# A change to a kernel

A Trainium2 kernel in raw Bass. Each change is traced through the code before it is run; then its result is given, and at the end why.

## The inputs

From the reference program:

~~~python
D_MODEL = 1024
BATCH = 1
SEQ = 256
DEPTH = 2
HEAD_DIM = 64
POOL_WIDTH = D_MODEL // 4
POOL_WINDOWS = (2, 4, 8, 16)
N_POOL_GROUPS = len(POOL_WINDOWS)
POOL_GROUP_DIM = POOL_WIDTH // N_POOL_GROUPS
CONV_WIDTH = (3 * D_MODEL) // 8
CONV_KERNEL = 31
SGU_WIDTH = D_MODEL - POOL_WIDTH - CONV_WIDTH
SGU_HEADS = SGU_WIDTH // HEAD_DIM
CHUNK = 128
D_MIX = POOL_WIDTH + CONV_WIDTH + SGU_WIDTH
D_IN = POOL_WIDTH + 2 * CONV_WIDTH + 2 * SGU_WIDTH
D_FF = ((8 * D_MODEL // 3 + 127) // 128) * 128
N_EXPERTS = 8
TOP_K = 2
D_FF_EXPERT = 7 * D_MODEL // 2
N_MOD = 6
EPS = 1e-6
CTX_LEN = 256
GRID_W = 64
HG_WIDTH = D_MODEL // 2
HG_DIM = 128
HG_HEADS = HG_WIDTH // HG_DIM
CHUNK_2 = 64
DA_WIDTH = D_MODEL // 4
DA_HEADS = 4
DA_V = DA_WIDTH // DA_HEADS
DA_QK = DA_V // 2
DA_QK_WIDTH = DA_HEADS * 2 * DA_QK
Q_BLOCK = 128
ROPE_THETA = 10000.0
ROPE_AXIS_DIM = DA_QK // 2
FT_WIDTH = D_MODEL // 4
FT_GROUPS = 4
MIX_WIDTH = HG_WIDTH + DA_WIDTH + FT_WIDTH
def setup_inputs(seed=0):
    out = dict(first_inputs(seed))
    for name, value in second_inputs(seed + 1).items():
        if name != "x":
            out[name + "_2"] = value
    return out
def setup_inputs(seed=0):
    import zlib
    import numpy as np
    out = dict(_drawn_inputs(seed))
    spreads = {}
    factors = {'conv_b': 5.903,
     'conv_ln_b': 4.011,
     'router_b': 4.011,
     'norm_g_2': 3.037,
     'hg_lb_logits_2': 8.0,
     'hg_onorm_2': 8.0,
     'da_subln_2': 8.0}
    for name, (base, spread) in spreads.items():
        noise = np.random.default_rng([zlib.crc32(name.encode()), seed]).standard_normal(out[name].shape)
        drawn = base * np.exp(spread * noise) if base else spread * noise
        out[name] = __import__('jax').numpy.asarray(drawn.astype(out[name].dtype))
    for name, factor in factors.items():
        out[name] = (out[name] * factor).astype(out[name].dtype)
    return out
~~~

## The kernel

This version passes the check below. Parts that the changes do not touch are left out, as marked.

~~~python
import math
from contextlib import ExitStack
import numpy as np
import concourse.bass as bass
from concourse import mybir
ALU = mybir.AluOpType
ACT = mybir.ActivationFunctionType
F32 = mybir.dt.float32
U8 = mybir.dt.uint8
I32 = mybir.dt.int32
AX_X = mybir.AxisListType.X
P = 128
D = 1024
KC = D // P
SEQ = 256
# ... lines 16 to 30 left out
HG = 512
HEADS = 4
LEVELS = 7
STRIP = 32
STRIP_LEVEL = 2
# ... lines 36 to 38 left out
class Count:
    def __init__(self):
        self.n, self.k, self.per, self.it = {}, {}, {}, None
    def up(self, sem, by=1):
        s = id(sem)
        if self.it is None:
            self.n[s] = self.n.get(s, 0) + by
            return self.n[s]
        assert s in self.per, sem
        self.k[s] = self.k.get(s, 0) + by
        return self.it * self.per[s] + (self.n.get(s, 0) + self.k[s])
    def at(self, sem):
        s = id(sem)
        now = self.n.get(s, 0) + self.k.get(s, 0)
        return now if self.it is None else self.it * self.per[s] + now
    def begin(self, it, *per):
        self.it, self.per, self.k = it, {id(s): n for s, n in per}, {}
    def end(self, passes):
        for s, n in self.per.items():
            assert self.k.get(s, 0) == n, (self.k.get(s, 0), n)
            self.n[s] = self.n.get(s, 0) + n * passes
        self.it, self.per, self.k = None, {}, {}
# ... lines 61 to 86 left out
LAST_READ = {}
for _r in range(ROUNDS):
    for _k in range(KC):
        for _q, (_bh, _, _, _) in enumerate(strips_of(_r)):
            LAST_READ[gu_slot(_bh, _k)] = (_r, _k, _q)
LAST_READ = {at: n for n, at in LAST_READ.items()}
def shape_constants():
# ... lines 94 to 97 left out
    masks = np.zeros((P, 2, LEVELS - STRIP_LEVEL, STRIP), np.uint8)
    for lv in range(STRIP_LEVEL, LEVELS):
# ... lines 100 to 103 left out
        masks[:, 0, lv - STRIP_LEVEL] = np.take_along_axis(forward, same_strip, 1)
        masks[:, 1, lv - STRIP_LEVEL] = np.take_along_axis(backward, same_strip, 1)
    eye = np.take_along_axis(ident, same_strip, 1)
    band = np.zeros((SEQ, 4, SEQ), np.float32)
    for g, w in enumerate(POOL_WINDOWS):
# ... lines 109 to 137 left out
def program(nc, a, out, stages):
    ctx = ExitStack()
    with ctx:
        def sb(name, shape, dt=F32):
            return ctx.enter_context(nc.sbuf_tensor("sb_" + name, shape, dt))
        def sem(name):
            return ctx.enter_context(nc.semaphore(name))
# ... lines 145 to 154 left out
        mask_words = sb("mask_words", [P, 2 * (LEVELS - STRIP_LEVEL) * STRIP // 4], I32)
        masks = mask_words[:, :].bitcast(U8).rearrange("p (d l t) -> p d l t", d=2, l=LEVELS - STRIP_LEVEL)
# ... lines 157 to 168 left out
        free_marks = sb("free_marks", [1, 16])
# ... lines 170 to 233 left out
        kd_tok = view(0, 2, HG)
        block_prod = view(1024, 2, HG)
        scores = view(2048, 2, 2, HG)
        f_tok = view(4096, 4, 2, HG)
        qT_of = {2: view(8192, HEADS, 4 * P), 3: view(8192, HEADS, TX * P)}
        v_tok = view(10240, 4, HG)
        dvft = view(12288, 4, 512)
        g_tok = view(14336, 4, HG)
        xn_flat = xn[:, :, :].rearrange("p s n -> p (s n)")
        gate_flat = gate_bc[:, :, :].rearrange("p s n -> p (s n)")
        o_tok = part(hT_flat, 0, 4, HG)
        q_dec = part(hT_flat, 2048, 2, 2, HG)
        state = part(mix_flat, 1024, 2, HEADS, P)
        dqk = part(mix_flat, 0, 4, 512)
        bounds = view(14336, 2, 2, HG)
        bound_tmp = view(11264, 2, HG)
        one_less_bound = view(9216, 2, HG)
        dqkT = part(xn_flat, 0, 4, 512)
        f_T = part(xn_flat, 0, 2, HG)
        o_square = part(xn_flat, 1024, 2, HG)
# ... lines 254 to 257 left out
        k_dec = part(gate_flat, 0, 2, 2, HG)
# ... lines 259 to 313 left out
        silu_done = sem("silu_done")
        hb_done = sem("hb_done")
# ... lines 316 to 377 left out
        SGU_BANK = (4, 5, 2)
        LOGIT, TOP, EQ1, CUM, SEL1, EQ2, SEL2, SEL, DIFF, EXPD, W1, W2, COMB, POS = range(14)
        loaded = {}
        final_gain = gate_bc[:, 1, :]
        params2_in = sem("params2_in")
        bounds_exp_in = sem("bounds_exp_in")
        bounds_exp = sem("bounds_exp")
        lam_in = sem("lam_in")
        lam_exp = sem("lam_exp")
        in_copied = sem("in_copied")
        forget_ready = sem("forget_ready")
        roped = sem("roped")
        dqk_turned = sem("dqk_turned")
        dqkT_ready = sem("dqkT_ready")
        attn_scores = sem("attn_scores")
        attn_max = sem("attn_max")
        attn_exp = sem("attn_exp")
        attn_w = sem("attn_w")
        attn_wT = sem("attn_wT")
        attn_wT_sb = sem("attn_wT_sb")
        attn_o = sem("attn_o")
        attn_o_sb = sem("attn_o_sb")
        head_ss = sem("head_ss")
        out_normed = sem("out_normed")
        out_turned = sem("out_turned")
        out_copied = sem("out_copied")
        gates_turned = [sem(f"gates_turned{d}") for d in range(2)]
        gates_T = [sem(f"gates_T{d}") for d in range(2)]
        gates_used = [sem(f"gates_used{d}") for d in range(2)]
# ... lines 407 to 412 stand in the diff
        state_ps = [sem(f"state_ps{d}") for d in range(2)]
        state_done = [sem(f"state_done{d}") for d in range(2)]
        scan_o = [sem(f"scan_o{d}") for d in range(2)]
        o_added = [sem(f"o_added{d}") for d in range(2)]
        SCAN = [(2, 3), (3, 2), (0, 1), (1, 0)]
        LAST = 3
        FIRST = {2: 0, 3: 1, 0: 0, 1: 1}
        MX, NMX, DEN, RDEN, LAM, HS = 24, 26, 28, 30, 32, 36
        def out_bank(L, n, t):
            return (4, 0, 2, 6)[t] + n if L >= 2 and T_OUT[L] == 4 else (4, 6)[t] + n if L >= 2 else (2, 6)[t] + n
        def down_bank(T, n, t):
            return ((4, 5, 0, 1), (2, 3, 4, 5))[n][t] if T == 4 else 2 + 2 * n + t
        def o_bank(d):
            return psum[:, d, :]
        def turn_bank(d):
# ... lines 428 to 433 stand in the diff
            return sum(2 * T_OUT[m] for m in stages if m < L) + (TX if L >= 2 else 0)
        block = ctx.enter_context(nc.Block())
        ada = [a["ada_w"][l].rearrange("(p k) n -> p k n", k=KC) for l in range(2)] + \
              [a["w_mod_2"][l].rearrange("(p k) n -> p k n", k=KC) for l in range(2)]
        w_in1 = [a["w_in"][l].rearrange("(k p) n -> p k n", p=P) for l in range(2)]
        w_out1 = [a["w_out"][l].rearrange("(k p) n -> p k n", p=P) for l in range(2)]
        w_in2 = [a["w_in_2"][l].rearrange("(k p) n -> p k n", p=P) for l in range(2)]
        w_out2 = [a["w_out_2"][l].rearrange("(k p) n -> p k n", p=P) for l in range(2)]
        ffn_gate = a["ffn_w_gate"][0].rearrange("(k p) n -> p k n", p=P)
        ffn_up = a["ffn_w_up"][0].rearrange("(k p) n -> p k n", p=P)
        ffn_down = a["ffn_w_down"][0].rearrange("(k p) n -> p k n", p=P)
        ffn2_in = [a["w_ffn_in_2"][l].rearrange("(k p) n -> p k n", p=P) for l in range(2)]
        ffn2_down = [a["w_ffn_out_2"][l].rearrange("(k p) n -> p k n", p=P) for l in range(2)]
        moe_gate = a["moe_w_gate"][0].rearrange("e (k p) n -> e p k n", p=P)
        moe_up = a["moe_w_up"][0].rearrange("e (k p) n -> e p k n", p=P)
        moe_down = a["moe_w_down"][0].rearrange("e (k p) n -> e p k n", p=P)
        C1_COLS = [(256, 384), (640, 384), (0, 256), (1408, 384), (1024, 384)]
        C2_COLS = [2560, 3072, 1536, 2048, 512, 0, 1024]
        DOWN = [(n, kb) for n in range(2) for kb in range(3)]
        T_IN = [2, 2, 4, 4]
        T_OUT = [2, 2, 4, 2]
        slot_k1024 = [w.rearrange("p k n -> p (k n)").rearrange("p (k n) -> p k n", n=D)
                      for w in [r[:, :, :] for r in ring] + moe_ring[SLOTS:]]
        slot_k2048 = [r[:, :, :].rearrange("p k n -> p (k n)").rearrange("p (k n) -> p k n", n=2048) for r in ring]
        slot_gu = [w.rearrange("p k (h n) -> p k h n", h=2) for w in slot_k1024]
        @block.sync
        def _(sp):
            c = Count()
            L = 0
            def const(dst, src, sem=late_in):
                sp.dma_start(dst, src).then_inc(sem, 16)
                loaded[id(sem)] = loaded.get(id(sem), 0) + 16
            def claim(j, it=0, step=0):
                frd = freed_of(L)[j]
                sp.wait_ge(frd, it + (c.at(frd) + step + 1))
# ... lines 469 to 488 left out
            def ffn(gate, up, down):
# ... lines 490 to 497 left out
                for s, (n, kb) in enumerate(DOWN):
                    plain(down[:, kb * 8:min(kb * 8 + 8, FFC), n * 512:(n + 1) * 512])
                    mods(with_down[s])
            def moe(batch):
                def expert(e):
                    for s in range(21):
# ... lines 504 to 507 left out
                        if s < 14:
                            u, half = divmod(s, 2)
                            for h, w in enumerate((moe_gate, moe_up)):
# ... lines 511 to 531 left out
            for n, name in enumerate(("c", "c_2", "c_ctx_2")):
# ... lines 533 to 547 left out
            def late_consts():
# ... lines 549 to 551 left out
                for l in range(2):
                    for n, name in enumerate(("sgu_ln_g", "sgu_ln_b")):
                        const(sgu_ln[:, 2 * l + n, :], a[name][l:l + 1, :].to_broadcast((P, SGU_W)))
# ... lines 555 to 559 left out
                const(final_gain, a["final_norm_g"].rearrange("(o n) -> o n", o=1).to_broadcast((P, D)))
# ... lines 561 to 565 left out
            for L in stages:
                if L < 2:
                    for s, (lo, w) in enumerate(C1_COLS):
# ... lines 569 to 575 left out
                else:
                    l = L - 2
                    for j, lo in enumerate(C2_COLS[:SLOTS]):
# ... lines 579 to 582 left out
                    for dst, src in ((dft_tok, a["k_dft_tok"].rearrange("(t p) n -> p t n", p=P)),
                                     (dft_ch, a["k_dft_ch"]),
                                     (onorm, a["hg_onorm_2"][l:l + 1, :].to_broadcast((P, P))),
                                     (subln, a["da_subln_2"][l:l + 1, :].to_broadcast((P, 64))),
                                     (lam4, a["da_lambda_2"][l:l + 1].rearrange("o n d -> o (n d)").to_broadcast((P, P)))):
                        sp.dma_start(dst, src).then_inc(params2_in, 16)
                    if l:
                        src = a["hg_lb_logits_2"].rearrange("(o d) l n -> o (d l n)", o=1).to_broadcast((P, 4 * HG))
# ... lines 591 to 610 left out
        def banks(lo, n=1):
# ... lines 612 to 615 left out
        def _(pe):
            c = Count()
# ... lines 618 to 625 left out
            def transpose(dst, src, n=P):
                return pe.transpose(dst, src, ident[0:n, 0:n])
# ... lines 628 to 705 left out
            def mixer1(L):
# ... lines 707 to 731 left out
                for n in range(TX * CC):
                    t, j = n // CC, n % CC
                    dst = psum[:, SGU_BANK[n // 2], (n % 2) * SEQ:(n % 2 + 1) * SEQ]
                    pe.matmul(dst, v_n[:, t, j * P:(j + 1) * P],
                              sgu_wT[:, 2 * j:2 * j + 2, :].rearrange("p h q -> p (h q)"), start=True, stop=False)
                    lo = (L * SGU_HEADS + 2 * j) * P
                    mm = pe.matmul(dst, ones[0:1, :], sgu_bias[0:1, lo:lo + 2 * P], start=False, stop=True)
# ... lines 739 to 750 left out
            def out_proj(L):
                j = [take(L), take(L)]
                for t in range(T_OUT[L]):
                    for n in range(2):
# ... lines 755 to 764 left out
                        if t == T_OUT[L] - 1:
                            owed.append(freed_of(L)[j[n]])
                tile_in()
            def mixer2(L):
                W = T_OUT[L]
                units = [(t, h) for t in range(W) for h in range(HEADS)]
# ... lines 771 to 793 left out
                def values(u):
# ... lines 795 to 799 left out
                    for n, kt in enumerate(kts):
# ... lines 801 to 810 left out
                def tile(j, t, turned=None):
                    dst = tile_bank()
                    for k in range(KC):
                        mm = pe.matmul(dst, hT[:, k, t * P:(t + 1) * P], ring[j][:, k, :],
# ... lines 815 to 822 left out
                def fourier(half, n):
                    dst = tile_bank()
                    s, lo = n // 2, 256 + (n % 2) * P
                    for t in range(TX):
                        if half:
                            mm = pe.matmul(dst[:, 0:SEQ], dft_ch[:, t, :], fu[:, t * SEQ:(t + 1) * SEQ],
                                           start=(t == 0), stop=(t == TX - 1))
                        else:
                            mm = pe.matmul(dst, dvft[:, 2 * s + t, lo:lo + P], dft_tok[:, t, :],
# ... lines 832 to 834 left out
                for n, (b, t) in enumerate(FIRST_TILES[L]):
# ... lines 836 to 864 left out
                for h in range(HEADS):
                    dst = tile_bank()[:, 0:W * P]
                    for k in range(KC):
                        mm = pe.matmul(dst, ring[j][:, k, h * P:(h + 1) * P], hT[:, k, 0:W * P],
# ... lines 869 to 875 left out
                for t in range(W):
# ... lines 877 to 883 left out
                for t in range(W):
# ... lines 885 to 891 left out
                def turn_gates(n):
                    for d, t in enumerate(SCAN[n]):
                        if n:
                            pe.wait_ge(gates_T[d], c.up(gates_T[d]))
                        if n >= 2:
                            pe.wait_ge(state_done[d], c.up(state_done[d]))
                        for h in range(HEADS):
                            tr = transpose(turn_bank(d)[:, h * P:(h + 1) * P], f_tok[:, t, d, h * P:(h + 1) * P])
                        tr.then_inc(gates_turned[d], 1)
                def near(d, dst, k, q):
                    for h in range(HEADS):
                        for b in range(4):
                            at = slice(h * P + STRIP * b, h * P + STRIP * (b + 1))
                            mm = pe.matmul(dst[STRIP * b:STRIP * (b + 1), h * STRIP:(h + 1) * STRIP], k[:, at], q(at),
                                           start=True, stop=True)
                    return mm
                def level(n, d, lv):
                    t = SCAN[n][d]
                    dst, k, q = level_bank(d, lv), k_dec[:, n % 2, d, :], q_dec[:, n % 2, d, :]
                    pe.wait_ge(level_qk[d], c.up(level_qk[d]))
                    if lv == LEVELS - 1:
                        if n and SCAN[n - 1][d] < W:
                            pe.wait_ge(far_scores[d], c.up(far_scores[d], 3))
                        near(d, dst[:, HEADS * STRIP:], k, lambda at: qT[:, at.start // P, t * P + at.start % P:t * P + at.start % P + STRIP])
                    if lv >= STRIP_LEVEL:
                        mm = near(d, dst, k, lambda at: q[:, at])
                    else:
                        m = P >> (lv + 1)
                        for h in range(HEADS):
                            for b in range(1 << lv):
                                key = 2 * m * b + m * d
                                query = 2 * m * b + m * (1 - d)
                                mm = pe.matmul(dst[key:key + m, h * m:(h + 1) * m], k[:, h * P + key:h * P + key + m],
                                               q[:, h * P + query:h * P + query + m], start=True, stop=True)
                    mm.then_inc(level_ps[d], 1)
                def turn_keys(n, d, decayed):
                    pe.wait_ge(gates_T[d], c.at(gates_T[d]) + 1)
                    pe.wait_ge(level_qk[d], decayed)
                    for h in range(HEADS):
                        tr = transpose(turn_bank(d)[:, h * P:(h + 1) * P], k_dec[:, n % 2, d, h * P:(h + 1) * P])
                    tr.then_inc(kd_turned[d], 1)
                def new_state(n, d):
                    t = SCAN[n][d]
                    pe.wait_ge(kd_ready[d], c.up(kd_ready[d]))
                    for h in range(HEADS):
                        mm = pe.matmul(turn_bank(d)[:, h * P:(h + 1) * P], kd_tok[:, d, h * P:(h + 1) * P],
                                       v_tok[:, t, h * P:(h + 1) * P], start=True, stop=True)
                    mm.then_inc(state_ps[d], 1)
                def outputs(n, d):
                    t = SCAN[n][d]
                    if n == LAST:
# ... lines 943 to 949 stand in the diff
                        at = slice(h * P, (h + 1) * P)
                        if n:
                            pe.matmul(o_bank(d)[:, at], q_dec[:, n % 2, d, at], state[:, d, h, :], start=True, stop=False)
                        mm = pe.matmul(o_bank(d)[:, at], scores[:, n % 2, d, at], v_tok[:, t, at], start=(n == 0), stop=True)
                    mm.then_inc(scan_o[d], 1)
                if L == 3:
                    pe.wait_ge(forget_ready, c.up(forget_ready, 8))
                turn_gates(0)
                for n, step in enumerate(SCAN):
                    decayed = [c.up(sem) if n else 0 for sem in level_qk]
                    for lv in reversed(range(LEVELS)):
                        for d in range(2):
                            if step[d] < W:
                                level(n, d, lv)
                        for d in range(2):
                            if n and lv == 6:
                                turn_keys(n - 1, d, decayed[d])
                            if n and lv == 5:
                                new_state(n - 1, d)
                            if n and lv == 4 - d:
                                if SCAN[n - 1][d] < W:
                                    outputs(n - 1, d)
                                else:
                                    c.up(level_put[d], LEVELS - 1)
                        if n < LAST and lv == 1:
                            turn_gates(n + 1)
                for d in range(2):
                    c.up(gates_T[d])
                    outputs(LAST, d)
                for s in range(W // 2):
# ... lines 980 to 982 left out
                for t in range(W):
# ... lines 984 to 986 left out
                    for h in range(HEADS):
# ... lines 988 to 990 left out
                pe.wait_ge(gate_ready, c.up(gate_ready, W // 2))
            def ffn(L, T):
# ... lines 993 to 1006 left out
                for n, (b, t) in enumerate(cover_tiles(T)):
# ... lines 1008 to 1022 left out
                for b in range(len(js), 11):
                    j = take(L)
                    for cc in range(2):
# ... lines 1026 to 1031 left out
                        for half, dst in enumerate(ff_banks(u, T)):
                            lo = half * GU + cc * P
                            for k in range(KC):
                                mm = pe.matmul(dst, ring[j][:, k, lo:lo + P], hT[:, k, 0:T * P],
# ... lines 1036 to 1041 left out
                        if n == 0:
                            pe.wait_ge(hb_done, hidden + 4)
                            for at, (first, t) in enumerate(cover_tiles(T)):
# ... lines 1045 to 1061 left out
                gated = T_OUT[L]
                for s, (n, kb) in enumerate(DOWN):
# ... lines 1064 to 1124 left out
            def scatter(done=scattered):
                if done is scattered:
# ... lines 1127 to 1130 left out
                for t in range(TX):
# ... lines 1132 to 1136 left out
                    mm.then_inc(done, 1)
            def moe(batch):
# ... lines 1139 to 1141 left out
                def expert(first=False, last=False):
# ... lines 1143 to 1147 left out
                    def gate_up(r):
                        for k in range(KC):
                            for q, (bh, g, lo, w) in enumerate(strips_of(r)):
# ... lines 1151 to 1156 left out
                                if (r, k, q) in LAST_READ:
                                    done = freed[LAST_READ[r, k, q] % 7]
                                    if (k, q) == (KC - 1, 3):
                                        owed.append(done)
                                    else:
                                        mm.then_inc(done, 1)
# ... lines 1163 to 1229 left out
            for n, (height, lo) in enumerate(PACKS):
# ... lines 1231 to 1242 left out
            for L in stages:
# ... lines 1244 to 1266 left out
                else:
                    ffn(L, T_OUT[L])
# ... lines 1269 to 1276 left out
        def _(act):
            c = Count()
# ... lines 1279 to 1296 left out
            def square(src, junk, at, done=ss_ready):
                act.activation(junk, src, ACT.Square, accum_out=st[:, at:at + 1]).then_inc(done, 1)
                act.wait_ge(done, c.up(done))
# ... lines 1300 to 1306 left out
            def y_square(done, t, n, bank):
                act.wait_ge(done, c.up(done))
# ... lines 1309 to 1322 left out
            def out_norm(L):
                for t in range(T_OUT[L]):
# ... lines 1325 to 1378 left out
            def mixer2(L):
                W = T_OUT[L]
                units = W * HEADS
                def copied(dst, f):
                    act.wait_ge(proj, c.up(proj))
                    act.activation(dst, psum[:, tiles[0] % 2, 0:dst.shape[1]], f).then_inc(in_copied, 1)
                    tiles[0] += 1
                def attention(u):
                    if 0 <= u - 1 < units:
                        act.wait_ge(attn_wT, c.up(attn_wT))
                        n = 4 if (u - 1) // HEADS < TX else 2
                        act.activation(wT[:, (u - 1) % 2, 0:n, :].rearrange("p k q -> p (k q)"),
                                       psum[:, 6, 0:n * P], ACT.Copy).then_inc(attn_wT_sb, 1)
                    if u < units:
                        act.wait_ge(attn_max, c.up(attn_max))
                        N = 512 if u // HEADS < TX else SEQ
# ... lines 1395 to 1399 left out
                    if 2 <= u < units + 2 and (u - 2) % HEADS == HEADS - 1:
                        act.wait_ge(attn_o, c.up(attn_o, HEADS))
                        act.activation(od_tok[:, (u - 2) // HEADS, :], psum[:, 7, 0:256], ACT.Copy).then_inc(attn_o_sb, 1)
                tiles = [0]
                for n, (b, t) in enumerate(FIRST_TILES[L]):
# ... lines 1405 to 1420 left out
                        attention(n)
                        if fourier_step(L, n):
                            half, f = fourier_step(L, n)
                            copied(mixT[:, 6 + f % 2, (f // 2) * SEQ:(f // 2 + 1) * SEQ] if half else fu, ACT.Copy)
                for t in range(4):
                    copied(v_tok[:, t, :], ACT.Copy)
                    attention(8 + t)
                for h in range(HEADS):
                    copied(qT_of[L][:, h, :], ACT.Silu)
                    attention(12 + h)
                attention(16)
                for t in range(W):
                    copied(g_tok[:, t, :], ACT.Silu)
                    if t == 0:
                        attention(17)
                def heads_out(n, width, lo):
                    act.wait_ge(head_ss, c.up(head_ss))
                    act.activation(st[:, HS:HS + 4 * W], st[:, HS:HS + 4 * W], ACT.Sqrt, bias=eps[:, :], scale=1.0 / width)\
                        .then_inc(root_ready, 1)
                    for t in range(W):
                        act.wait_ge(out_turned, c.up(out_turned))
                        act.activation(mixT[:, lo:lo + n, t * P:(t + 1) * P],
                                       psum[:, 4 + t % 2, 0:n * P].rearrange("p (c t) -> p c t", c=n), ACT.Copy)\
                            .then_inc(out_copied, 1)
                heads_out(2, 64, 4)
                heads = lambda ap: ap.rearrange("p (h n) -> p h n", h=HEADS)
                def gates(n):
                    for d in range(2):
# ... lines 1449 to 1454 stand in the diff
                gates(0)
                for n, step in enumerate(SCAN):
                    if n:
                        for d in range(2):
                            act.wait_ge(kd_turned[d], c.up(kd_turned[d]))
                            act.activation(kd_tok[:, d, :], turn_bank(d), ACT.Copy).then_inc(kd_ready[d], 1)
                    for d in range(2):
                        if step[d] < W:
                            act.wait_ge(level_put[d], c.up(level_put[d], LEVELS - STRIP_LEVEL))
                            for b in range(4):
                                r = slice(STRIP * b, STRIP * (b + 1))
# ... lines 1466 to 1472 stand in the diff
                        if n < LAST and lv == 0:
                            gates(n + 1)
                        for d in range(2):
                            if step[d] < W:
                                act.wait_ge(level_ps[d], c.up(level_ps[d], LEVELS - 1 if lv else 1))
                                m = P >> (lv + 1)
                                for b in range(1 << lv):
                                    key, query = 2 * m * b + m * d, 2 * m * b + m * (1 - d)
                                    ins = act.activation(
                                        heads(scores[key:key + m, n % 2, d, :])[:, :, query:query + m],
                                        level_bank(d, lv)[key:key + m, 0:HEADS * m].rearrange("p (h n) -> p h n", h=HEADS),
                                        ACT.Copy)
                                ins.then_inc(far_scores[d], 1)
                for d in range(2):
                    c.up(gates_used[d])
                for s in range(W // 2):
                    copy_gate(s, (6, 2)[s])
                heads_out(4, P, 0)
                out_norm(L)
            def ffn(L, T):
                ffT, sg = ff_space(T)
                sg_tok, _ = cover_space(T)
                with_gu, with_down = mods_of_ffn(L)
                for n in range(4):
                    if n == cover_turn(T):
                        norm_copy(L, 1, T - 1, 4)
                    act.wait_ge(gu_done, c.up(gu_done))
                    act.activation(sg_tok[:, n, :], psum[:, n, 0:GU], ACT.Silu).then_inc(silu_done, 1)
# ... lines 1501 to 1586 left out
            for L in stages:
# ... lines 1588 to 1608 left out
                else:
                    ffn(L, T_OUT[L])
        @block.vector
        def _(dve):
            c = Count()
# ... lines 1614 to 1620 left out
            def mods_to_columns(M, groups, bank):
                for g in groups:
# ... lines 1623 to 1625 left out
                    ins = TT(at(modcol[:, M % 2, 16 * g:16 * (g + 1), :]),
                             psum[:, bank, lo:lo + 48].rearrange("p (q b s) -> p q b s", q=4, b=4),
                             at(bias.to_broadcast((P, 16, 3))), ALU.add)
# ... lines 1629 to 1653 left out
            def diagonal(dst, L, i, s):
                g = gcol[:, L % 2, i, s, :].rearrange("p (k o) -> p k o", o=1)
                TT(dst, ident[:, :].rearrange("p (o f) -> p o f", o=1).to_broadcast((P, KC, P)),
                   g.to_broadcast((P, KC, P)), ALU.mult).then_inc(diag_ready, 1)
# ... lines 1658 to 1660 left out
            def norm(t, dst=None):
                inverse(RS + t)
                TS(xn[:, t % 2, :] if dst is None else dst, x[:, t, :], st[:, RS + t:RS + t + 1], None, ALU.mult)\
# ... lines 1664 to 1671 left out
            def gated_add(done, t, n, bank):
                dve.wait_ge(done, c.up(done))
# ... lines 1674 to 1681 left out
            def gate_half(done, t, n, bank):
# ... lines 1683 to 1693 left out
            def out_norm(L):
                dve.wait_ge(gate_ready, c.up(gate_ready, max(T_OUT[L] // 2, 1)))
                for t in range(T_OUT[L]):
                    step = gated_add if L < 2 else gate_half
                    step(w_out_done, t, 0, out_bank(L, 0, t))
                    if t:
                        norm_copy(L, 1, t - 1, 4)
                    step(w_out_done, t, 1, out_bank(L, 1, t))
# ... lines 1702 to 1704 left out
            def mixer1(L):
# ... lines 1706 to 1753 left out
                def rows_of(i):
                    return lnw[:, i, :].rearrange("p (o t) -> p o t", o=1).to_broadcast((P, CC, SEQ))
# ... lines 1756 to 1769 left out
            def mixer2(L):
                W = T_OUT[L]
# ... lines 1772 to 1774 left out
                for t in range(TX):
# ... lines 1776 to 1778 left out
                    cos = X(rope[:, t, 0, :]).to_broadcast((P, 16, 32))
                    TT(r1.rearrange("p (g n) -> p g n", g=16), dqk[:, t, :].rearrange("p (g n) -> p g n", g=16), cos, ALU.mult)
                    for h in range(2):
                        sin = rope[:, t, 1, :].rearrange("p (o a h j) -> p o a h j", o=1, a=2, h=2)[:, :, :, h, :]\
                            .to_broadcast((P, 16, 2, 8))
# ... lines 1784 to 1801 left out
                pairs = lam4.rearrange("p (a b d) -> p a b d", a=2, b=2)
                tmp = rope_tmp[:, 0, 0:64].rearrange("p (a d) -> p a d", a=2)
                link(TT(tmp, pairs[:, :, 0, :], pairs[:, :, 1, :], ALU.mult))
# ... lines 1805 to 1814 left out
                def attention_max(u):
                    N = 512 if u // HEADS < TX else SEQ
# ... lines 1817 to 1820 left out
                def attention_weights(u):
                    N = 512 if u // HEADS < TX else SEQ
# ... lines 1823 to 1828 left out
                units = W * HEADS
# ... lines 1830 to 1837 left out
                        if fourier_step(L, n):
                            c.up(in_copied)
                    if n < units:
                        attention_weights(n)
                c.up(in_copied, 8 + W)
                def head_norm(tok, width, gain, times):
                    n = HEADS * width
                    four = lambda ap: ap.rearrange("p (h n) -> p h n", h=HEADS)
                    for t in range(W):
                        tmp = (o_square if times is not None else od_square)[:, t % 2, 0:n]
                        link(TT(tmp, tok[:, t, :], tok[:, t, :], ALU.mult))
                        ins = dve.reduce_sum(st[:, HS + 4 * t:HS + 4 * t + 4], four(tmp), AX_X)
                    ins.then_inc(head_ss, 1)
                    dve.wait_ge(root_ready, c.up(root_ready))
                    link(dve.reciprocal(st[:, HS:HS + 4 * W], st[:, HS:HS + 4 * W]))
                    for t in range(W):
                        r = st[:, HS + 4 * t:HS + 4 * t + 4].rearrange("p (h o) -> p h o", o=1).to_broadcast((P, HEADS, width))
                        o = four(tok[:, t, :])
                        link(TT(o, o, r, ALU.mult))
                        ins = TT(o, o, X(gain).to_broadcast((P, HEADS, width)), ALU.mult)
                        if times is not None:
                            link(ins)
                            ins = TT(tok[:, t, :], tok[:, t, :], times[:, t, :], ALU.mult)
                        ins.then_inc(out_normed, 1)
                dve.wait_ge(attn_o_sb, c.up(attn_o_sb, W))
                head_norm(od_tok, 64, subln, None)
                for s in range(W // 2):
                    diagonal(diag_mix[:, s, :, :], L, 0, s)
                dve.wait_ge(in_copied, c.at(in_copied))
# ... lines 1867 to 1886 stand in the diff
                    want = SCAN[n][d] < W
# ... lines 1888 to 1925 stand in the diff
                        if n:
                            ins = STT(state[:, d, h, :], state[:, d, h, :], whole(n, d)[:, h:h + 1], new, ALU.mult, ALU.add)
                        else:
                            ins = dve.tensor_copy(state[:, d, h, :], new)
                    ins.then_inc(state_done[d], 1)
                def add_outputs(n, d):
                    t = SCAN[n][d]
                    dve.wait_ge(scan_o[d], c.up(scan_o[d]))
                    if n in (0, 2):
                        ins = dve.tensor_copy(o_tok[:, t, :], o_bank(d))
                    else:
                        ins = TT(o_tok[:, t, :], o_tok[:, t, :], o_bank(d), ALU.add)
                    ins.then_inc(o_added[d], 1)
                for n, step in enumerate(SCAN):
                    start_pair(n)
                    for lv in reversed(range(LEVELS)):
                        for d in range(2):
                            level(n, d, lv)
                        for d in range(2):
                            if n and lv == 3 - d:
                                if SCAN[n - 1][d] < W:
                                    add_outputs(n - 1, d)
                                update_state(n - 1, d)
                for d in range(2):
                    add_outputs(LAST, d)
                c.up(o_added[0], 3 if L == 2 else 1)
                c.up(o_added[1], 3 if L == 2 else 1)
                for d in range(2):
                    dve.wait_ge(o_added[d], c.up(o_added[d]))
                head_norm(o_tok, P, onorm, g_tok)
                for s in range(W // 2):
                    diagonal(diag_ffn[:, s, :, :], L, 1, s)
                out_norm(L)
            def ffn(L, T):
                ffT, sg = ff_space(T)
                sg_tok, hb_tok = cover_space(T)
                for n in range(4):
                    if n == cover_turn(T):
                        norm_copy(L, 1, T - 1, 4)
                    dve.wait_ge(silu_done, c.up(silu_done))
                    TT(hb_tok[:, n, :], sg_tok[:, n, :], psum[:, n, GU:2 * GU], ALU.mult).then_inc(hb_done, 1)
                for u in range(2 * cover_loads(T), FFC):
                    dve.wait_ge(silu_done, c.up(silu_done))
                    TT(ffT[:, u, :], sg[:, u % 2, :], ff_banks(u, T)[1], ALU.mult).then_inc(hb_done, 1)
                groups = [(M, n // 4) for loads in sum(mods_of_ffn(L), []) for M, n in loads if n % 4 == 3]
                if groups:
                    dve.wait_ge(mods_turned, c.up(mods_turned, len(groups)))
                for M in sorted({M for M, _ in groups}):
                    mods_to_columns(M, [g for m, g in groups if m == M], 7)
                if groups:
                    layer_columns(L + 1)
                dve.wait_ge(gate_ready, c.up(gate_ready, max(T // 2, 1)))
                step = gated_add if L < 2 else gate_half
                for t in range(T):
                    step(down_done, t, 0, down_bank(T, 0, t))
                for t in range(T):
                    step(down_done, t, 1, down_bank(T, 1, t))
# ... lines 1983 to 1991 left out
            def route():
# ... lines 1993 to 1997 left out
                bias = router_bias.rearrange("p (o e) -> p o e", o=1).to_broadcast((P, TX, E_))
# ... lines 1999 to 2091 left out
            def add_scattered(t, done=scattered):
                dve.wait_ge(done, c.up(done))
# ... lines 2094 to 2106 left out
            for L in stages:
# ... lines 2108 to 2111 left out
                else:
                    mixer2(L)
                if L == 1:
                    norm_copy(1, 1, 1, 4)
                    route()
                    over = moe(0)
                    with dve.If(over > 0):
                        for batch in range(1, BATCHES):
                            moe(batch)
                    dve.tensor_copy(st[:, 60:61], eps[:, :]).then_inc(last_y_copied, 1)
                    norm_copy(2, 0, 2, 4)
                    for t in range(TX):
                        add_scattered(t, last_scattered).then_inc(x_ready, 1)
                        c.up(x_ready)
                    for t in range(TX):
                        inverse(RS + t)
                        STT(x[:, t, :], x[:, t, :], st[:, RS + t:RS + t + 1], final_gain, ALU.mult, ALU.mult)\
                            .then_inc(x_ready, 1)
                        c.up(x_ready)
                        if t == 0:
                            norm_copy(2, 0, 3, 4)
                    for t in range(TX):
                        norm(t)
                    for t in range(TX):
                        norm_copy(2, 0, t, 4)
                else:
                    ffn(L, T_OUT[L])
                    if L == 2:
                        for t in (2, 3):
# ... lines 2141 to 2146 stand in the diff
                pool.memset(free_marks[0:1, n:n + 1], 0.0).then_inc(free, 1)
            pool.memset(ones[:, :], 1.0).then_inc(ones_set, 1)
            pool.memset(pool_bd, 0.0).then_inc(pool_cleared, 1)
            for L in stages:
                if L == 1:
                    pool.wait_ge(x_ready, start_x(1) + TX)
# ... lines 2153 to 2158 stand in the diff
        "conv_ln_g", "conv_ln_b", "sgu_ln_g", "sgu_ln_b", "sgu_w", "sgu_b", "w_out", "ffn_w_gate", "ffn_w_up",
        "ffn_w_down", "router_w", "router_b", "moe_w_gate", "moe_w_up", "moe_w_down", "final_norm_g", "c_2", "ctx_2",
        "c_ctx_2", "w_mod_2", "b_mod_2", "norm_g_2", "w_in_2", "w_out_2", "hg_lb_logits_2", "hg_onorm_2",
        "da_lambda_2", "da_subln_2", "w_ffn_in_2", "w_ffn_out_2"]
def kernel(**inputs):
    import concourse.bacc as bacc
    from concourse.bass_utils import run_bass_kernel_spmd
    nc = bacc.Bacc("TRN2", target_bir_lowering=False, num_devices=1)
    arrays, aps = {}, {}
    for name in _INS:
        arrays[name] = np.ascontiguousarray(inputs[name])
    arrays.update(shape_constants())
    for name, v in arrays.items():
        aps[name] = nc.dram_tensor(name, v.shape, mybir.dt.from_np(v.dtype), kind="ExternalInput").ap()
    out = nc.dram_tensor("out", (1, SEQ, D), F32, kind="ExternalOutput").ap()
    build(nc, aps, out)
    r = run_bass_kernel_spmd(nc, [arrays], core_ids=[0])
    return r.results[0]["out"]
~~~

## The check

Each version is built for the chip and then run in the instruction-level simulator with its race detector on. The run must end, and the outputs must be finite and agree with the reference within bounds. A version can fail by a data race, a semaphore race, a deadlock, NaN or inf, wrong values, a read of memory that it has not written, or a refusal by the build. The simulator fills memory that was never written with NaN and refuses most reads of bytes that still belong to an earlier tile.

## Change 1, to the kernel above

~~~diff
--- before.py
+++ after.py
@@ -407,6 +407,7 @@
         level_qk = [sem(f"level_qk{d}") for d in range(2)]
         level_ps = [sem(f"level_ps{d}") for d in range(2)]
         level_put = [sem(f"level_put{d}") for d in range(2)]
+        blocks_done = [sem(f"blocks_done{d}") for d in range(2)]
         far_scores = [sem(f"far_scores{d}") for d in range(2)]
         kd_turned = [sem(f"kd_turned{d}") for d in range(2)]
         kd_ready = [sem(f"kd_ready{d}") for d in range(2)]
@@ -428,6 +429,14 @@
             return psum[:, 2 + d, :]
         def level_bank(d, lv):
             return psum[:, 4 + 2 * (lv % 2) + d, :]
+        def products(d, m):
+            if m == 1:
+                return f_T[:, d, :]
+            lo = HG - 2 * HG // m
+            return block_prod[:, d, lo:lo + HG // m]
+        def whole(n, d):
+            lo = HG - 8 + 4 * (n % 2)
+            return block_prod[:, d, lo:lo + HEADS]
         def fourier_step(L, n):
             return (n % 2, n // 2) if n < 2 * T_OUT[L] else None
         def start_x(L):
@@ -943,7 +952,7 @@
                         pe.wait_ge(level_qk[d], c.up(level_qk[d]))
                         pe.wait_ge(far_scores[d], c.up(far_scores[d], 3))
                         pe.wait_ge(state_done[d], c.up(state_done[d]))
-                    pe.wait_ge(level_put[d], c.up(level_put[d], LEVELS))
+                    pe.wait_ge(level_put[d], c.up(level_put[d], LEVELS - STRIP_LEVEL))
                     if n and SCAN[n - 1][d] < W:
                         pe.wait_ge(o_added[d], c.up(o_added[d]))
                     for h in range(HEADS):
@@ -1449,6 +1458,8 @@
                         act.wait_ge(gates_turned[d], c.up(gates_turned[d]))
                         if n:
                             act.wait_ge(gates_used[d], c.up(gates_used[d]))
+                            if SCAN[n - 1][d] >= W:
+                                act.wait_ge(level_put[d], c.at(level_put[d]) - (LEVELS - 2))
                         act.activation(f_T[:, d, :], turn_bank(d), ACT.Copy)
                         act.activation(k_dec[:, n % 2, d, :], turn_bank(d), ACT.Identity, bias=ones[:, 0:1], scale=-1.0)\
                             .then_inc(gates_T[d], 1)
@@ -1466,7 +1477,6 @@
                                 ins = act.activation(heads(scores[r, n % 2, d, :])[:, :, r], near_scores[r, n % 2, d, :]
                                                      .rearrange("p (h n) -> p h n", h=HEADS), ACT.Copy)
                             ins.then_inc(far_scores[d], 1)
-                            c.up(level_put[d], STRIP_LEVEL)
                         else:
                             c.up(level_put[d], LEVELS - 1)
                     for lv in (1, 0):
@@ -1867,20 +1877,13 @@
                 qT = qT_of[L]
                 heads = lambda ap: ap.rearrange("p (h n) -> p h n", h=HEADS)
                 near = lambda ap: ap.rearrange("p (h n) -> p h n", h=HEADS)
-                def products(d, m):
-                    if m == 1:
-                        return f_T[:, d, :]
-                    lo = HG - 2 * HG // m
-                    return block_prod[:, d, lo:lo + HG // m]
                 def start_pair(n):
                     for d, t in enumerate(SCAN[n]):
                         dve.wait_ge(gates_T[d], c.up(gates_T[d]))
                         if t < W:
                             TT(heads(q_dec[:, n % 2, d, :]), qT[:, :, t * P:(t + 1) * P], heads(f_T[:, d, :]), ALU.mult)\
                                 .then_inc(level_qk[d], 1)
-                def whole(n, d):
-                    lo = HG - 8 + 4 * (n % 2)
-                    return block_prod[:, d, lo:lo + HEADS]
+                            c.up(level_qk[d])
                 def level(n, d, lv):
                     m = P >> (lv + 1)
                     pairs = HG // (2 * m)
@@ -1888,38 +1891,38 @@
                     to, of = 1 - d, d
                     if want:
                         dve.wait_ge(level_ps[d], c.up(level_ps[d]))
-                    if lv == LEVELS - 2 and not want:
-                        dve.wait_ge(gates_used[d], c.at(gates_used[d]))
-                    elif lv < LEVELS - 1:
-                        dve.wait_ge(level_put[d], c.at(level_put[d]))
+                        if lv == LEVELS - 1:
+                            dve.wait_ge(level_qk[d], c.at(level_qk[d]))
+                    if lv < LEVELS - 1:
+                        dve.wait_ge(blocks_done[d], c.up(blocks_done[d]))
+                        if want:
+                            dve.wait_ge(level_qk[d], c.at(level_qk[d]))
+                        else:
+                            dve.wait_ge(level_put[d], c.at(level_put[d]))
                     g = products(d, m).rearrange("p (n two o) -> p n two o", two=2, o=1)
                     blocks = lambda ap: ap.rearrange("p (n two m) -> p n two m", two=2, m=m)
                     if want:
                         q = blocks(q_dec[:, n % 2, d, :])[:, :, to, :]
                         TT(q, q, g[:, :, of, :].to_broadcast((P, pairs, m)), ALU.mult)
                     k = blocks(k_dec[:, n % 2, d, :])[:, :, of, :]
-                    ins = TT(k, k, g[:, :, to, :].to_broadcast((P, pairs, m)), ALU.mult)
-                    if want or lv == 0:
-                        ins.then_inc(level_qk[d], 1)
-                    dst = whole(n, d) if lv == 0 else products(d, 2 * m)
-                    ins = TT(dst.rearrange("p (n o) -> p n o", o=1), g[:, :, 0, :], g[:, :, 1, :], ALU.mult)
-                    if lv == LEVELS - 1:
-                        ins.then_inc(gates_used[d], 1)
+                    done = level_qk[d] if want or lv == 0 else level_put[d]
+                    TT(k, k, g[:, :, to, :].to_broadcast((P, pairs, m)), ALU.mult).then_inc(done, 1)
+                    c.up(done)
+                    if lv == 0:
+                        c.up(blocks_done[d])
                     if want and lv >= STRIP_LEVEL:
                         s = near(near_scores[:, n % 2, d, :])
                         ps = level_bank(d, lv)
                         if lv == LEVELS - 1:
                             diag = eye[:, :].rearrange("p (o n) -> p o n", o=1).to_broadcast((P, HEADS, STRIP))
                             link(TT(s, near(ps[:, P:2 * P]), diag, ALU.mult))
+                        else:
+                            dve.wait_ge(level_put[d], c.at(level_put[d]))
                         mask = X(masks[:, d, lv - STRIP_LEVEL, :]).to_broadcast((P, HEADS, STRIP))
                         dve.copy_predicated(s, mask, near(ps[:, 0:P])).then_inc(level_put[d], 1)
-                    elif lv < LEVELS - 1:
-                        ins.then_inc(level_put[d], 1)
-                    if lv == LEVELS - 1:
-                        c.up(gates_used[d])
-                    if want or lv < LEVELS - 1:
                         c.up(level_put[d])
                 def update_state(n, d):
+                    dve.wait_ge(blocks_done[d], c.at(blocks_done[d]))
                     dve.wait_ge(state_ps[d], c.up(state_ps[d]))
                     for h in range(HEADS):
                         new = turn_bank(d)[:, h * P:(h + 1) * P]
@@ -2141,6 +2144,7 @@
                             norm_copy(3, 0, t, 6)
         @block.gpsimd
         def _(pool):
+            c = Count()
             pool.memset(cond[:, :, :], 0.0).then_inc(cond_cleared, 1)
             pool.memset(eps[:, :], EPS)
             for n, free in enumerate(freed + freed2):
@@ -2153,6 +2157,26 @@
                     pool.dma_start(router, a["router_w"][0].rearrange("(k p) e -> p k e", p=P)).then_inc(router_in, 16)
                     pool.dma_start(router_bias, a["router_b"].to_broadcast((P, E_))).then_inc(router_in, 16)
                     pool.dma_start(iota, a["k_iota"]).then_inc(router_in, 16)
+                if L >= 2:
+                    for n, step in enumerate(SCAN):
+                        for lv in reversed(range(LEVELS)):
+                            for d, t in enumerate(step):
+                                m = P >> (lv + 1)
+                                if lv == LEVELS - 1:
+                                    pool.wait_ge(gates_T[d], c.up(gates_T[d]))
+                                    if n:
+                                        pool.wait_ge(level_qk[d], c.up(level_qk[d], LEVELS + 1 if SCAN[n - 1][d] < T_OUT[L] else 1))
+                                else:
+                                    pool.wait_ge(blocks_done[d], c.at(blocks_done[d]))
+                                g = products(d, m).rearrange("p (n two) -> p n two", two=2)
+                                to = whole(n, d) if lv == 0 else products(d, 2 * m)
+                                pool.tensor_tensor(to, g[:, :, 0], g[:, :, 1], ALU.mult).then_inc(blocks_done[d], 1)
+                                c.up(blocks_done[d])
+                                if lv == LEVELS - 1:
+                                    pool.wait_ge(blocks_done[d], c.at(blocks_done[d]))
+                                    pool.memset(free_marks[0:1, 15:16], 0.0).then_inc(gates_used[d], 1)
+                    for d in range(2):
+                        c.up(level_qk[d], LEVELS + 1)
 def build(nc, a, out, stages=(0, 1, 2, 3)):
     program(nc, a, out, stages)
 _INS = ["x", "c", "ada_w", "ada_b", "mix_norm_g", "ffn_norm_g", "w_in", "pool_w", "pool_scale", "conv_w", "conv_b",
~~~

### Trace

1. Hunks in order.
   - `blocks_done[d]` adds two semaphores.
   - `products` and `whole` move to the outer scope and still name `f_T` and `block_prod`.
   - PE `outputs` counts 5 `level_put` increments instead of 7.
   - ACT `gates` gains a `level_put` wait where the previous step is not wanted; an ACT `c.up(level_put, 2)` goes.
   - DVE `start_pair` counts its `level_qk` increment.
   - DVE `level` loses the product instruction and the `gates_used` increment. It gains waits on `blocks_done` and `level_qk`, and `level_put` is incremented by k writes or by `copy_predicated`.
   - `update_state` waits on `blocks_done`.
   - Pool gets a `Count` and the product chain for L >= 2, with a memset on `free_marks[0:1, 15:16]` incrementing `gates_used`.

2. Slices of `block_prod[:, d]`. `lo = HG - 2 * HG // m` gives m=2: 0..255, m=4: 256..383, m=8: 384..447, m=16: 448..479, m=32: 480..495, m=64: 496..503. `whole` is 504..507 for even n and 508..511 for odd n. They are disjoint. At lv 6, m=1, `g` is f_T as 256 pairs and the target has 256 elements. At lv 0 there are 4 pairs and 4 targets. All operands are in SBUF, which Pool may access, and they lie in the same partitions on both sides. Shapes close.

3. Count of `level_qk[d]`. A wanted step gives 1 from `start_pair` and 7 from the k writes, so 8. An unwanted step gives 1, at lv 0. PE waits for 1..7 through `level`, and `decayed` is the eighth. Pool adds `LEVELS + 1 if SCAN[n - 1][d] < T_OUT[L] else 1`, plus 8 after the loop. For L=2 (W=4) all steps are wanted: 32. For L=3 (W=2) steps (2,3) and (3,2) are unwanted: 1+1+8+8=18. Pool's total is the same.

4. Count of `level_put[d]`. Wanted: `copy_predicated` at lv 6..2, 5 increments, which is `LEVELS - STRIP_LEVEL` in both PE and ACT. Unwanted: `done` is `level_put` at lv 6..1, 6 increments, equal to the `LEVELS - 1` added by ACT and PE. Only DVE increments it, so no other engine can meet a wait early.

5. Count of `blocks_done[d]`. Pool makes 7 per step. DVE counts lv 5..0, six waits, and `if lv == 0: c.up(blocks_done[d])` adds the seventh without a wait. At n=0, lv 5 waits for 1 (the m=2 product) and lv 0 waits for 6 (the m=64 product). At n=2 the first wait is 15. The counts agree.

6. Can ACT overwrite f_T while DVE still reads it? `gates_used` now proves only Pool's read. For a wanted step ACT has already waited for five `level_put`, and the lv 6 `copy_predicated` follows the f_T reads on DVE's strict FIFO. For an unwanted step `c.at(level_put[d]) - (LEVELS - 2)` is base+6-5=base+1, the lv 6 k write, the last f_T reader. Pool's memset follows `pool.wait_ge(blocks_done[d], c.at(blocks_done[d]))`, so Pool's own read is complete. This closes.

7. DVE's read-after-write chains. The Trainium skill's VectorE page says a same-engine read after write needs a semaphore. At lv 6 wanted, `c.at(level_qk[d])` covers the `start_pair` write; at lv 5..0 the previous k increment covers q and k, because q is issued before k. Unwanted steps use `level_put` for k. `copy_predicated` on `s` is covered by `link` at lv 6 and by `level_put` below. Closed.

8. PSUM reuse. Lv 4 uses the bank of lv 6, 4+d. PE writes it after lv 5's k increment, which DVE issues after lv 6's `copy_predicated` on a FIFO queue. Lv 1 follows lv 3 in the same way, and ACT's reads at lv 1 and 0 are covered by `far_scores`. No conflict is found.

9. Pool's read-after-write and write-after-read. Lv < 6 waits for the preceding product of the same d. The GPSIMD page's warning about different cores does not bite, since every core keeps its partitions, and the wait is there anyway. At n >= 1 Pool waits for the full `level_qk` of step n-1, behind every DVE read of the old products. `whole(n)` replaces slot n-2, whose reader `update_state(n-2)` ran in step n-1 at lv 3 or 2, before the lv 0 increment. `update_state(n-1)` in step n waits for at least 7n+3, which covers `whole(n-1)`. Closed.

10. Deadlock? Pool step n needs `gates_T` and the completed DVE step n-1. DVE lv 5 needs Pool lv 6 of the same step. ACT `gates(n+1)` needs Pool lv 6 of step n, which does not wait for `gates(n+1)`. Pool makes 4 `gates_used` increments per layer and ACT counts 3+1. No cycle.

11. Start of a layer: Pool's n=0 writes wait only for `gates_T`. ACT issues it after `heads_out(2, 64, 4)`, which waits for `out_turned`, behind the attention output. DVE had the same `gates_T` wait. DVE work issued after that normalization is the `diag_mix` diagonals; their placement is left out. No printed line shows an overlap.

12. End of a layer: who waits for Pool's last product? At n=3, lv 0, Pool reads 496..503 and writes `whole(3, d)`, 508..511, and makes `blocks_done[d]` 28 in L=2. DVE's last wait is for 27. Its 28th count is only `c.up`. `update_state` is called for n-1 only, so at most for 2, with a wait of 21+3 or 21+4. Pool then only counts `c.up(level_qk[d], LEVELS + 1)`; it makes no further increment that anyone consumes before the next scan. DVE's lv 0 `level_qk` can complete while Pool's final instruction is in flight, since both read the m=64 product after 27. Nothing orders that Pool write with `add_outputs`, `head_norm`, `out_norm` or `ffn(2, 4)`. The next wait is for 29 in L=3, after the whole FFN and L=3's attention.

13. Does anything write those bytes in that interval? They are `view(1024, 2, HG)`, elements 1532..1535 and 2044..2047 of a time-shared area: `bounds` and `g_tok` share 14336, `one_less_bound` lies inside `qT_of`. The definitions of `ff_space(T)` and `cover_space(T)` are left out, as are some of the attention buffers. `ffT[:, u, :]` at T=4 takes 22 x 512 = 11264 elements. The area is the natural home, but the placement is not printed. Before the change the product was DVE's own, ordered with DVE's later writes; that order went with the removed instruction.

14. The semaphore total cannot be formed. The memset at column 15 repeats on one engine and nobody reads it; each repeat follows Pool's wait on a product issued after the previous memset.

15. Weighing: values, counts and progress all close. The one product that no wait covers before the FFN is Pool's `whole(LAST, d)`, unordered with other engines' use of the shared area before the next scan. A happens-before detector would report it once FFN or attention storage covers those bytes, which is likely but rests on unseen placement. The forecast is a data race at the end of the L=2 scan, with a pass as the alternative.

Verdict before the run: it fails with a data race (chance of passing: 39 in 100).

### Result

The version failed with a data race.

~~~text
RaceCondition: Single-core race (core 0)
WRITE(sb_arena) without proper synchronization with prior op READ(sb_arena) which is Pool instruction #86, but this WRITE is only synchronized with Pool instructions through #85.
Prior Instruction I-17965 :  PL TensorTensor wait:S[blocks_done0]>=27 out=[dt.float32@sb_arena_set+1532:[[16384, 128], [1, 4]]] in=[dt.float32@sb_arena_set+1520:[[16384, 128], [2, 4]], dt.float32@sb_arena_set+1521:[[16384, 128], [2, 4]]] op=AluOpType.mult  update:S[blocks_done0]++1
Current Instruction I-17053 : DVE TensorTensor wait:S[silu_done]>=27 out=[dt.float32@sb_arena_set+1024:[[16384, 128], [1, 512]]] in=[dt.float32@sb_arena_set+11264:[[16384, 128], [1, 512]], dt.float32@banks_set+512:[[4096, 128], [1, 512]]] op=AluOpType.mult  update:S[hb_done]++1
~~~

## Trying a fix

Step 12 found this: Pool's I-17965 is the product into `whole(3, 0)` at 1532, reading from 1520 after `blocks_done0` reached 27. DVE's I-17053 then writes 1024..1535. DVE must wait for count 28 on both sides; its `c.up` already counts it.

~~~diff
--- before.py
+++ after.py
@@ -1951,4 +1951,5 @@
                                 update_state(n - 1, d)
                 for d in range(2):
+                    dve.wait_ge(blocks_done[d], c.at(blocks_done[d]))
                     add_outputs(LAST, d)
                 c.up(o_added[0], 3 if L == 2 else 1)
~~~

At this loop `c.at(blocks_done[d])` is 28 in L=2 and 56 in L=3, which Pool's last product supplies without needing any later DVE work, so no cycle arises. DVE's FFN writes follow the wait, and ACT and PE pass through `head_ss` and `out_normed` first. No increment is added. The remaining risk is a second race in L=3, where unwanted steps run, or one over left-out placement. Chance of passing: 82 in 100.

The patched version passed the check.

The run confirms the one added line for both layers (the patched version was not run on a chip). The wait cures the fault for each d. It gives up the overlap of the last product of each `d` with `add_outputs` for that `d` and with the DVE work after it. A later wait, before DVE's `ffn`, was not run; whether ACT's FFN writes need that order too depends on the left-out placement of `cover_space`. The forecast's `out_normed` for PE rests on left-out lines; ACT's `head_ss` wait is printed.

## Why change 1 failed

The rule is the checker's: an access on one engine must be ordered, through a semaphore, with a later conflicting access on another. The Trainium skill's overview also calls unsynced concurrent access to the same memory a real hazard. `update_state` runs only for n-1, so no use of the last product supplied that order. Before the change the product was DVE's own instruction, and its `level_put` increment reached DVE again through PE's `outputs` and `scan_o`, ahead of the FFN write.

On a chip nothing orders the pair, yet Pool would have to lag through the head norm, the output norm and the first units of the FFN (the write at 1024 is `u` = 2, if `ffT` begins at element 0 as its size and the start of `sg` suggest); no run shows whether it does (not run).

The trace in hindsight. Step 12 decided it, and it holds. Step 13 rested on left-out lines for where `ffT` lies, and the result bears it out: the DVE write starts at 1024, and its other input, likely `sg`, starts at 11264, the size the step computed for `ffT`. The message reports Pool's read; step 12 dwelt on the write by the same instruction. The doubt in step 11 about the start of a layer also rested on left-out lines; the patched version, which leaves that start alone, passed the check.

To carry over. When a chain of instructions moves to another engine, check that its last instruction, even if its result is never used, is ordered before another engine writes the bytes that it reads or touches the bytes that it writes. A wait for its increment, on that engine or on one that it waits for in turn, is one way to supply the order; a counter advanced without a wait marks a place to look.
